# A change to a kernel

A Trainium2 kernel in raw Bass. Each change is traced through the code before it is run; then its result is given, and at the end why.

## The inputs

From the reference program:

~~~python
D_MODEL = 1024
BATCH = 1
SEQ = 512
DEPTH = 2
MEM_LEN = 256
RMS_EPS = 1e-6
POOL_GROUPS = 4
POOL_GROUP_W = D_MODEL // 16
POOL_W = POOL_GROUPS * POOL_GROUP_W
POOL_WINDOWS = (2, 4, 8, 16)
MOBA_HEADS = 4
MOBA_HD = D_MODEL // 16
MOBA_W = MOBA_HEADS * MOBA_HD
MOBA_BLOCK = 256
MOBA_TOPK = 3
MOBA_Q_CHUNK = 16
ROPE_THETA = 500000.0
ROPE_DIMS = MOBA_HD // 4
DN_HEADS = 8
DN_HD = D_MODEL // 16
DN_W = DN_HEADS * DN_HD
DN_CONV = 4
DN_CHUNK = 64
N_BRANCH = 3
OFF_POOL = 0
OFF_MOBA = OFF_POOL + POOL_W
OFF_DN_QKV = OFF_MOBA + 3 * MOBA_W
OFF_DN_BETA = OFF_DN_QKV + 3 * DN_W
OFF_DN_ALPHA = OFF_DN_BETA + DN_HEADS
OFF_DN_Z = OFF_DN_ALPHA + DN_HEADS
OFF_GATE = OFF_DN_Z + DN_W
IN_COLS = OFF_GATE + N_BRANCH * D_MODEL
XA_HEADS = 4
XA_HD = D_MODEL // 8
XA_W = XA_HEADS * XA_HD
DENSE_FF = 2816
N_EXPERTS = 8
MOE_TOPK = 2
EXPERT_FF = DENSE_FF // 2
N_DENSE = (DEPTH + 1) // 2
N_MOE = DEPTH // 2
kernel_name = "hybrid_pool_moba_gdn_moe_block"
~~~

The reference program's inputs, by name, type and shape:

~~~text
x: float32 [1, 512, 1024]
mem: float32 [1, 256, 1024]
positions: int32 [1, 512]
mix_norm_g: float32 [2, 1024]
w_in: float32 [2, 1024, 6160]
pool_w: float32 [2, 4, 64, 64]
pool_scale: float32 [2, 256]
dn_conv_w: float32 [2, 4, 1536]
dn_a_log: float32 [2, 8]
dn_dt_bias: float32 [2, 8]
dn_norm_g: float32 [2, 64]
w_up_pool: float32 [2, 256, 1024]
w_up_moba: float32 [2, 256, 1024]
w_up_dn: float32 [2, 512, 1024]
w_out: float32 [2, 1024, 1024]
xa_norm_g: float32 [2, 1024]
mem_norm_g: float32 [2, 1024]
xa_wq: float32 [2, 1024, 512]
xa_wkv: float32 [2, 1024, 1024]
xa_wo: float32 [2, 512, 1024]
ffn_norm_g: float32 [2, 1024]
dense_w_gate_up: float32 [1, 1024, 5632]
dense_w_down: float32 [1, 2816, 1024]
moe_router: float32 [1, 1024, 8]
moe_w_gate_up: float32 [1, 8, 1024, 2816]
moe_w_down: float32 [1, 8, 1408, 1024]
final_norm_g: float32 [1024]
~~~

## The kernel

This version passes the check below. Parts that the changes do not touch are left out, as marked.

~~~python
from contextlib import ExitStack
import numpy as np
import concourse.bass as bass
from concourse import mybir
F32 = mybir.dt.float32
F32R = mybir.dt.float32r
I32 = mybir.dt.int32
ALU = mybir.AluOpType
ACT = mybir.ActivationFunctionType
AX = mybir.AxisListType
P = 128
SEQ = 512
D = 1024
DEPTH = 2
MEM = 256
KT = D // P
TT = SEQ // P
RMS_EPS = 1e-6
POOL_WINDOWS = (2, 4, 8, 16)
HD = 64
PAIRS = 4
CH = 64
NC = SEQ // CH
MOBA_PAIRS = 2
XH = 4
FF = 1408
FT = FF // P
NE = 8
DENSE_PARTS = 2
UNIT = KT * P
BIG = FT * P
MIX_UNITS = 2 + 2 + MOBA_PAIRS * 2 + PAIRS * 4 + KT * 4 + KT + 4 + XH * 2 + KT // 2
LEVELS = 6
ROPE_HALF = 8
ROPE_THETA = 500000.0
NEG = -1e30
MAGIC = 12582912.0
V_MIXG, V_XAG, V_MEMG, V_FFNG, V_FING = 0, 8, 16, 24, 32
V_CONV = 40
V_POOLS = 88
V_DNG = 90
V_ALOG = 91
V_DTB = 95
V_DENSE = 99
NV = 100
C_ID, C_ONE, C_BONE, C_ROT, C_UB, C_VB = 0, 128, 256, 384, 512, 640
C_V64, C_U64, C_LOW, C_UPI, C_ID64, C_LV1 = 768, 832, 896, 960, 1024, 1088
C_LVT = 1152
C_CAUS = C_LVT + LEVELS * 64
C_CNT = C_CAUS + SEQ
C_FREQ = C_CNT + 2 * SEQ
C_RANK = C_FREQ + 1
C_EPS = C_RANK + NE
NCST = C_EPS + 1
# ... lines 55 to 92 left out
def program(nc, x_t, mem_t, pos, cst, vec, wsm, wst, wdn, out_t):
    ctx = ExitStack()
    with ctx:
        def sb(name, shape, dt=F32):
            return ctx.enter_context(nc.sbuf_tensor(name, shape, dt))
        def sem(name):
            return ctx.enter_context(nc.semaphore(name))
        X = sb("X", [P, KT, SEQ])
        h_hi = sb("h_hi", [P, KT, SEQ], F32R)
        h_lo = sb("h_lo", [P, KT, SEQ], F32R)
        C = sb("C", [P, NCST])
        vecs = sb("vecs", [P, NV])
        NSM = 2 * P + KT * 16 + KT * NE
        wsmall = sb("wsmall", [P, NSM])
        raw = sb("raw", [P, 2, BIG])
        w_hi = sb("w_hi", [P, 2, BIG], F32R)
        w_lo = sb("w_lo", [P, 2, BIG], F32R)
        ropeC = sb("ropeC", [P, SEQ])
        ropeS = sb("ropeS", [P, SEQ])
# ... lines 112 to 116 left out
        tE = sb("tE", [P, SEQ])
        B_hi = sb("B_hi", [P, FT, SEQ], F32R)
        B_lo = sb("B_lo", [P, FT, SEQ], F32R)
        AR_COLS = 11500
        with ExitStack() as same:
            def first(name, shape, dt):
                return same.enter_context(nc.sbuf_tensor(name, shape, dt))
# ... lines 124 to 128 left out
        AR = sb("AR", [P, AR_COLS])
        at = [0]
        def arena(*shape):
            n = int(np.prod(shape))
            a = AR[:, at[0]:at[0] + n]
            at[0] += n
            assert at[0] <= AR_COLS, at[0]
            if len(shape) == 2:
                return a.rearrange("p (a b) -> p a b", a=shape[0])
            if len(shape) == 3:
                return a.rearrange("p (a b c) -> p a b c", a=shape[0], b=shape[1])
            return a
        ps = ctx.enter_context(nc.psum_tensor("ps", [P, 8, SEQ], F32))
        ident = C[:, C_ID:C_ID + P]
        id64 = C[:, C_ID64:C_ID64 + CH]
        at[0] = 0
        Vt = arena(TT, 256)
        vh = arena(TT, P)
        qT = arena(SEQ)
# ... lines 148 to 163 left out
        at_cv = at[0]
        cv = arena(3, 4 + SEQ)
        end_cv, at[0] = at[0], at_cv
        XX, MT, P1 = (arena(NC, CH) for _ in range(3))
        at[0] = end_cv
        qkv = arena(3, SEQ)
        zz = arena(SEQ)
        E1, E2, A_, AT, XT = (arena(NC, CH) for _ in range(5))
        kd, kg, vb, Uu, wT, aq, oo = (arena(NC, CH) for _ in range(7))
        St = arena(CH)
        vn = arena(CH)
        ost = arena(NC)
        at[0] = 0
        cg = arena(NE, SEQ)
        lg, oh1, oh2, tt1, comb = (arena(TT, NE) for _ in range(5))
        m1, m2, m3 = (arena(TT) for _ in range(3))
        cb = arena(TT, P)
        gu = arena(SEQ)
        at[0] = 2 * KT * MEM
        xv = arena(2, XH * P)
        xvh = arena(2, P)
        xq = arena(SEQ)
        xk = arena(MEM)
        xp = arena(MEM)
        xpT = arena(2, SEQ)
        xst = arena(4)
        memx = arena(KT, MEM)
        at[0] = 0
        final = arena(KT, SEQ)
        gts = [tB, tC, tD]
        load_x = sem("load_x")
        load_mem = sem("load_mem")
        load_pos = sem("load_pos")
        load_cst = sem("load_cst")
        load_vec = sem("load_vec")
        load_sm = sem("load_sm")
        raw_full = [sem(f"raw_full{s}") for s in range(2)]
        raw_free = [sem(f"raw_free{s}") for s in range(2)]
        split_full = [sem(f"split_full{s}") for s in range(2)]
        split_free = [sem(f"split_free{s}") for s in range(2)]
        pool_own = sem("pool_own")
        act_own = sem("act_own")
        dve_own = sem("dve_own")
        acc_free = [sem(f"acc_free{s}") for s in range(2)]
        to_act = sem("to_act")
        to_dve = sem("to_dve")
        act_pe = sem("act_pe")
        dve_pe = sem("dve_pe")
        act_dve = sem("act_dve")
        dve_act = sem("dve_act")
        dve_sp = sem("dve_sp")
        store_out = sem("store_out")
        block = ctx.enter_context(nc.Block())
        @block.sync
        def _(sp):
            sp.dma_start(C[:, :], cst).then_inc(load_cst, 16)
            sp.dma_start(tA[:, :].bitcast(I32), pos.to_broadcast([P, SEQ])).then_inc(load_pos, 16)
            sp.dma_start(X[:, :, :], x_t).then_inc(load_x, 16)
            for s in range(2):
                sp.sem_inc(raw_free[s], 1)
            with sp.Fori(0, DEPTH) as lay:
                sp.wait_ge(dve_sp, 1).then_inc(dve_sp, -1)
                sp.dma_start(vecs[:, :], vec[bass.ds(lay, 1)].rearrange("a p n -> (a p) n")).then_inc(load_vec, 16)
                sp.dma_start(wsmall[:, :], wsm[bass.ds(lay, 1)].rearrange("a p n -> (a p) n")).then_inc(load_sm, 16)
                with sp.Fori(0, MIX_UNITS // 2) as i:
                    for s in range(2):
                        sp.wait_ge(raw_free[s], 1).then_inc(raw_free[s], -1)
                        sp.dma_start(raw[:, s, 0:UNIT],
                                     wst[bass.ds(lay * (MIX_UNITS + DENSE_PARTS * 2 * FT) + i * 2 + s, 1)]
                                     .rearrange("a p n -> (a p) n")).then_inc(raw_full[s], 16)
                with sp.Fori(0, lay * (NE - DENSE_PARTS) + DENSE_PARTS) as e:
                    with sp.Fori(0, FT) as i:
                        for s in range(2):
                            sp.wait_ge(raw_free[s], 1).then_inc(raw_free[s], -1)
                            sp.dma_start(raw[:, s, 0:UNIT],
                                         wst[bass.ds(lay * (MIX_UNITS + DENSE_PARTS * 2 * FT) + MIX_UNITS
                                                     + e * (2 * FT) + i * 2 + s, 1)]
                                         .rearrange("a p n -> (a p) n")).then_inc(raw_full[s], 16)
                    with sp.Fori(0, KT // 2) as i:
                        for s in range(2):
                            sp.wait_ge(raw_free[s], 1).then_inc(raw_free[s], -1)
                            sp.dma_start(raw[:, s, :],
                                         wdn[bass.ds(lay * (DENSE_PARTS * KT) + e * KT + i * 2 + s, 1)]
                                         .rearrange("a p n -> (a p) n")).then_inc(raw_full[s], 16)
            sp.wait_ge(dve_sp, 1).then_inc(dve_sp, -1)
            sp.wait_ge(dve_sp, 1).then_inc(dve_sp, -1)
            sp.dma_start(out_t, final).then_inc(store_out, 16)
            sp.wait_ge(store_out, 16)
        @block.gpsimd
        def _(pool):
            for s in range(2):
                pool.sem_inc(split_free[s], 1)
            def split(s, n):
                pool.wait_ge(raw_full[s], 16).then_inc(raw_full[s], -16)
                pool.wait_ge(split_free[s], 1).then_inc(split_free[s], -1)
                nc.gpsimd.tensor_copy(w_hi[:, s, 0:n], raw[:, s, 0:n]).then_inc(pool_own, 1)
                pool.wait_ge(pool_own, 1).then_inc(pool_own, -1)
                nc.gpsimd.tensor_tensor(w_lo[:, s, 0:n], raw[:, s, 0:n], w_hi[:, s, 0:n].bitcast(F32),
                                        ALU.subtract).then_inc(pool_own, 1)
                pool.wait_ge(pool_own, 1).then_inc(pool_own, -1)
                pool.sem_inc(raw_free[s], 1)
                pool.sem_inc(split_full[s], 1)
            with pool.Fori(0, DEPTH) as lay:
                with pool.Fori(0, MIX_UNITS // 2):
                    for s in range(2):
                        split(s, UNIT)
                with pool.Fori(0, lay * (NE - DENSE_PARTS) + DENSE_PARTS):
                    with pool.Fori(0, FT):
                        for s in range(2):
                            split(s, UNIT)
                    with pool.Fori(0, KT // 2):
                        for s in range(2):
                            split(s, BIG)
        @block.tensor
        def _(pe):
            mm = nc.tensor.matmul
            def prod3(acc, whi, wlo, xhi, xlo, start, stop):
                mm(acc, wlo, xhi, start=start, stop=False)
                mm(acc, whi, xlo, start=False, stop=False)
                return mm(acc, whi, xhi, start=False, stop=stop)
            def unit(s, hi, lo, n=SEQ, nk=KT):
                pe.wait_ge(split_full[s], 1).then_inc(split_full[s], -1)
                pe.wait_ge(acc_free[s], 1).then_inc(acc_free[s], -1)
                for k in range(nk):
                    last = prod3(ps[:, s, 0:n], w_hi[:, s, k * P:(k + 1) * P], w_lo[:, s, k * P:(k + 1) * P],
                                 hi[:, k, 0:n], lo[:, k, 0:n], k == 0, k == nk - 1)
                return last
            def sumsq(n=SEQ):
                for k in range(KT):
                    pe.wait_ge(act_pe, 1).then_inc(act_pe, -1)
                    mm(ps[:, 2, 0:n], C[:, C_ONE:C_ONE + P], (tA, tE)[k % 2][:, 0:n],
                       start=(k == 0), stop=(k == KT - 1)).then_inc(to_act, 1)
            def both(o, a, b, n):
                for h in range(2):
                    q = slice(h * HD, (h + 1) * HD)
                    last = mm(o(q), a(q), b(q), start=True, stop=True)
                return last
            def cs(n):
                return slice(n * CH, (n + 1) * CH)
            pe.wait_ge(load_cst, 16)
            for s in range(2):
                pe.sem_inc(acc_free[s], 1)
            with pe.Fori(0, DEPTH) as lay:
                pe.wait_ge(load_sm, 16).then_inc(load_sm, -16)
                sumsq()
                pe.wait_ge(dve_pe, 1).then_inc(dve_pe, -1)
                for s in range(2):
                    unit(s, h_hi, h_lo).then_inc(to_dve, 1)
                for b in range(2):
                    pe.wait_ge(dve_pe, 1).then_inc(dve_pe, -1)
                    mm(ps[:, 2 + b, :], wsmall[:, b * P:(b + 1) * P], (tB, tC)[b][:, :],
                       start=True, stop=True).then_inc(to_dve, 1)
                for s in range(2):
# ... lines 317 to 319 left out
                    for t in range(TT):
                        for k in range(4):
                            last = prod3(ps[:, 2 + t, 0:256], h_hi[:, 4 * s + k, t * P:(t + 1) * P],
                                         h_lo[:, 4 * s + k, t * P:(t + 1) * P],
                                         w_hi[:, s, k * 256:(k + 1) * 256], w_lo[:, s, k * 256:(k + 1) * 256],
                                         s == 0 and k == 0, s == 1 and k == 3)
                    last.then_inc(to_act, 1)
                pe.wait_ge(act_pe, 1).then_inc(act_pe, -1)
                with pe.Fori(0, MOBA_PAIRS):
                    for s in range(2):
# ... lines 330 to 334 left out
                    for h in range(2):
                        q = slice(h * HD, (h + 1) * HD)
                        for t in range(TT):
# ... lines 338 to 343 left out
                            last.then_inc(to_act, 1)
                            pe.wait_ge(act_pe, 1).then_inc(act_pe, -1)
                            for k in range(nk):
                                last = mm(ps[q, 5, t * P:(t + 1) * P], vh[:, k, q], pT[:, k, :],
# ... lines 348 to 355 left out
                last.then_inc(to_act, 1)
                pe.wait_ge(act_pe, 1).then_inc(act_pe, -1)
                for n in range(NC):
                    for h in range(2):
# ... lines 360 to 365 left out
                mm(ps[:, 2, 128:160], C[:, C_BONE:C_BONE + P], tok[:, 0, :], start=True, stop=True).then_inc(to_act, 1)
                pe.wait_ge(act_pe, 1).then_inc(act_pe, -1)
                with pe.Fori(0, PAIRS):
                    for u in range(4):
                        unit(u % 2, h_hi, h_lo).then_inc(to_dve if u < 3 else to_act, 1)
                    for u in range(2):
                        pe.wait_ge(act_pe, 1).then_inc(act_pe, -1)
                        mm(ps[:, 2 + u, :], C[:, C_BONE:C_BONE + P], (tA, tE)[u][:, :], start=True, stop=True).then_inc(to_act, 1)
                    pe.wait_ge(dve_pe, 1).then_inc(dve_pe, -1)
# ... lines 375 to 378 left out
                    Q, K, V = (qkv[:, i, :] for i in range(3))
# ... lines 380 to 389 left out
                    for l in range(1, LEVELS):
# ... lines 391 to 393 left out
                        last.then_inc(to_act, 1)
                        pe.wait_ge(act_pe, 1).then_inc(act_pe, -1)
                        for n in range(NC):
                            both(lambda q: ps[q, 3, cs(n)], lambda q: XT[q, n, :], lambda q: P1[q, n, :], CH)
# ... lines 398 to 403 left out
                    last.then_inc(to_act, 1)
                    pe.wait_ge(act_pe, 1).then_inc(act_pe, -1)
                    for n in range(NC):
                        both(lambda q: ps[q, 4, 0:CH], lambda q: wT[q, n, :], lambda q: St[q, :], CH).then_inc(to_dve, 1)
# ... lines 408 to 417 left out
                with pe.Fori(0, KT):
# ... lines 419 to 422 left out
                    for br, (k0, k1) in enumerate(((0, 2), (2, 4), (4, 8))):
                        for k in range(k0, k1):
                            last = prod3(ps[:, 2 + br, :], w_hi[:, 1, k * P:(k + 1) * P], w_lo[:, 1, k * P:(k + 1) * P],
                                         B_hi[:, k, :], B_lo[:, k, :], k == k0, k == k1 - 1)
                    last.then_inc(to_dve, 1)
# ... lines 428 to 435 left out
                for u in range(4):
                    s = u % 2
                    pe.wait_ge(split_full[s], 1).then_inc(split_full[s], -1)
                    for t in range(2):
                        for k in range(2):
                            last = prod3(ps[:, 4 + t, :], N_hi[:, 2 * u + k, t * P:(t + 1) * P],
                                         N_lo[:, 2 * u + k, t * P:(t + 1) * P],
                                         w_hi[:, s, k * SEQ:(k + 1) * SEQ], w_lo[:, s, k * SEQ:(k + 1) * SEQ],
                                         u == 0 and k == 0, u == 3 and k == 1)
                    last.then_inc(to_act, 1)
                pe.wait_ge(act_pe, 1).then_inc(act_pe, -1)
                with pe.Fori(0, XH):
                    unit(0, h_hi, h_lo).then_inc(to_dve, 1)
                    unit(1, N_hi, N_lo, MEM).then_inc(to_dve, 1)
                    pe.wait_ge(dve_pe, 1).then_inc(dve_pe, -1)
                    for t in range(TT):
# ... lines 452 to 455 left out
                        last.then_inc(to_act, 1)
                        pe.wait_ge(act_pe, 1).then_inc(act_pe, -1)
                    for k in range(2):
                        last = mm(ps[:, 5, :], xvh[:, k, :], xpT[:, k, :], start=(k == 0), stop=(k == 1))
                    last.then_inc(to_dve, 1)
                    pe.wait_ge(dve_pe, 1).then_inc(dve_pe, -1)
                with pe.Fori(0, KT // 4):
                    for s in range(2):
                        pe.wait_ge(split_full[s], 1).then_inc(split_full[s], -1)
                        pe.wait_ge(acc_free[s], 1).then_inc(acc_free[s], -1)
                        for j in range(2):
                            for k in range(4):
                                c = (j * 4 + k) * P
                                last = prod3(ps[:, (s, 2 + s)[j], :], w_hi[:, s, c:c + P], w_lo[:, s, c:c + P],
                                             B_hi[:, k, :], B_lo[:, k, :], k == 0, k == 3)
                        last.then_inc(to_dve, 1)
# ... lines 472 to 475 left out
                        c = 2 * P + KT * 16 + k * NE
                        for part in (h_lo, h_hi):
                            last = mm(ps[:, 4 + t, 0:NE], part[:, k, t * P:(t + 1) * P].bitcast(F32), wsmall[:, c:c + NE],
                                      start=(k == 0 and part is h_lo), stop=(k == KT - 1 and part is h_hi))
                last.then_inc(to_dve, 1)
                with pe.Fori(0, NE):
                    pe.wait_ge(dve_pe, 1).then_inc(dve_pe, -1)
                    for t in range(TT):
                        last = mm(ps[:, 3, t * P:(t + 1) * P], cb[:, t, :], ident, start=True, stop=True)
                    last.then_inc(to_dve, 1)
                pe.wait_ge(dve_pe, 1).then_inc(dve_pe, -1)
                with pe.Fori(0, lay * (NE - DENSE_PARTS) + DENSE_PARTS):
                    with pe.Fori(0, FT):
                        unit(0, h_hi, h_lo).then_inc(to_act, 1)
                        unit(1, h_hi, h_lo).then_inc(to_dve, 1)
                    pe.wait_ge(dve_pe, 1).then_inc(dve_pe, -1)
                    with pe.Fori(0, KT // 2):
                        for s in range(2):
                            unit(s, B_hi, B_lo, nk=FT).then_inc(to_dve, 1)
            sumsq()
        @block.scalar
        def _(act):
            def fn(out, in_, f, *posts, **kw):
                nc.scalar.activation(out, in_, f, **kw).then_inc(act_own, 1)
                act.wait_ge(act_own, 1).then_inc(act_own, -1)
                for p in posts:
                    act.sem_inc(p, 1)
            def rsqrt(out, in_, scale, *posts):
                fn(out, in_, ACT.Ln, scale=scale, bias=C[0:out.shape[0], C_EPS:C_EPS + 1])
                fn(out, out, ACT.Exp, *posts, scale=-0.5)
            def norm(src, n=SEQ):
                for k in range(KT):
                    if k >= 2:
                        act.wait_ge(to_act, 1).then_inc(to_act, -1)
                    fn((tA, tE)[k % 2][:, 0:n], src[:, k, 0:n], ACT.Square, act_pe)
                for _ in range(2):
                    act.wait_ge(to_act, 1).then_inc(to_act, -1)
                rsqrt(rinv[:, 0:n], ps[:, 2, 0:n], 1.0 / D, act_dve)
            act.wait_ge(load_cst, 16)
            act.wait_ge(load_x, 16)
            for t in (ropeC, ropeS):
                act.wait_ge(dve_act, 1).then_inc(dve_act, -1)
                fn(t[:, :], t[:, :], ACT.Sin, act_dve)
            with act.Fori(0, DEPTH) as lay:
                act.wait_ge(dve_act, 1).then_inc(dve_act, -1)
                norm(X)
                for s in range(2):
                    act.wait_ge(to_act, 1).then_inc(to_act, -1)
                    act.sem_inc(split_free[s], 1)
                fn(Vt, ps[:, 2:6, 0:256], ACT.Copy, act_pe)
                with act.Fori(0, MOBA_PAIRS):
                    for h in range(2):
                        for t in range(TT):
                            nk = t + 1
                            act.wait_ge(dve_act, 1).then_inc(dve_act, -1)
                            fn(pr[:, 0:nk * P], sc[:, 0:nk * P], ACT.Exp, act_dve, bias=stat[:, 0:1], accum_out=stat[:, 1:2])
                            act.wait_ge(to_act, 1).then_inc(to_act, -1)
                            fn(pT[:, 0:nk, :].rearrange("p a b -> p (a b)"), ps[:, 4, 0:nk * P], ACT.Copy, act_pe)
                act.wait_ge(to_act, 1).then_inc(to_act, -1)
                fn(baT[0:16, :], ps[0:16, 2, :], ACT.Copy, act_pe)
                act.wait_ge(dve_act, 1).then_inc(dve_act, -1)
                fn(spl[:, 0], spl[:, 0], ACT.Exp)
                fn(spl[:, 0], spl[:, 0], ACT.Ln, bias=C[:, C_ONE:C_ONE + 1])
                fn(ealog, vecs[:, V_ALOG:V_ALOG + PAIRS], ACT.Exp)
                fn(spl[:, 1], ba[:, 0], ACT.Exp, act_dve, scale=-1.0)
                act.wait_ge(to_act, 1).then_inc(to_act, -1)
                fn(tok[:, 3, :], ps[:, 2, 0:32], ACT.Exp)
                fn(tok[:, 4, :], ps[:, 2, 64:96], ACT.Exp)
                fn(tok[:, 5, :], ps[:, 2, 128:160], ACT.Exp, act_pe, act_dve)
                with act.Fori(0, PAIRS):
                    for u in range(3):
                        act.wait_ge(dve_act, 1).then_inc(dve_act, -1)
                        fn(qkv[:, u, :], (tB, tC, tD)[u][:, :], ACT.Silu)
                        if u < 2:
                            fn((tA, tE)[u][:, :], qkv[:, u, :], ACT.Square, act_pe)
                    act.wait_ge(to_act, 1).then_inc(to_act, -1)
                    act.sem_inc(split_free[1], 1)
                    fn(zz, ps[:, 1, :], ACT.Silu, acc_free[1])
                    for u in range(2):
                        act.wait_ge(to_act, 1).then_inc(to_act, -1)
                        rsqrt((tA, tE)[u][:, :], ps[:, 2 + u, :], 1.0, act_dve)
                    act.wait_ge(to_act, 1).then_inc(to_act, -1)
                    fn(E1.rearrange("p a b -> p (a b)"), ps[:, 4, :], ACT.Exp)
                    fn(E2.rearrange("p a b -> p (a b)"), ps[:, 5, :], ACT.Exp, act_dve)
                    for l in range(1, LEVELS):
                        act.wait_ge(to_act, 1).then_inc(to_act, -1)
                        fn(P1.rearrange("p a b -> p (a b)"), ps[:, 2, :], ACT.Copy, act_pe)
                    act.wait_ge(to_act, 1).then_inc(to_act, -1)
                    fn(Uu.rearrange("p a b -> p (a b)"), ps[:, 2, :], ACT.Copy)
                    fn(wT.rearrange("p a b -> p (a b)"), ps[:, 3, :], ACT.Copy, act_pe)
                    act.wait_ge(dve_act, 1).then_inc(dve_act, -1)
                    rsqrt(ost, ost, 1.0 / HD, act_dve)
                with act.Fori(0, KT):
                    act.wait_ge(dve_act, 1).then_inc(dve_act, -1)
                    for b, s in enumerate((0, 1, 0)):
                        act.wait_ge(to_act, 1).then_inc(to_act, -1)
                        act.sem_inc(split_free[s], 1)
                        fn(gts[b][:, :], ps[:, s, :], ACT.Sigmoid, acc_free[s], act_dve)
                act.wait_ge(dve_act, 1).then_inc(dve_act, -1)
                act.wait_ge(dve_act, 1).then_inc(dve_act, -1)
                act.dma_start(memx, mem_t).then_inc(load_mem, 16)
                norm(X)
                act.wait_ge(load_mem, 16).then_inc(load_mem, -16)
                norm(memx, MEM)
                for u in range(4):
                    act.wait_ge(to_act, 1).then_inc(to_act, -1)
                    act.sem_inc(split_free[u % 2], 1)
                fn(xv, ps[:, 4:6, :], ACT.Copy, act_pe)
                with act.Fori(0, XH):
                    for t in range(TT):
                        act.wait_ge(dve_act, 1).then_inc(dve_act, -1)
                        fn(xp, ps[:, 3, 0:MEM], ACT.Exp, act_dve, bias=xst[:, 0:1], scale=float(P) ** -0.5,
                           accum_out=xst[:, 1:2])
                        act.wait_ge(to_act, 1).then_inc(to_act, -1)
                        fn(xpT[:, :, t * P:(t + 1) * P], ps[:, 4, 0:MEM].rearrange("p (a b) -> p a b", a=2), ACT.Copy, act_pe)
                act.wait_ge(dve_act, 1).then_inc(dve_act, -1)
                norm(X)
                act.wait_ge(dve_act, 1).then_inc(dve_act, -1)
                fn(m3, m3, ACT.Exp, act_dve)
                with act.Fori(0, lay * (NE - DENSE_PARTS) + DENSE_PARTS):
                    with act.Fori(0, FT):
                        act.wait_ge(to_act, 1).then_inc(to_act, -1)
                        act.sem_inc(split_free[0], 1)
                        act.wait_ge(dve_act, 1).then_inc(dve_act, -1)
                        fn(gu, ps[:, 0, :], ACT.Silu, acc_free[0], act_dve)
                act.wait_ge(dve_act, 1).then_inc(dve_act, -1)
            act.wait_ge(dve_act, 1).then_inc(dve_act, -1)
            norm(X)
        @block.vector
        def _(dve):
            V = nc.vector
            def v(ins, *posts):
                ins.then_inc(dve_own, 1)
                dve.wait_ge(dve_own, 1).then_inc(dve_own, -1)
                for p in posts:
                    dve.sem_inc(p, 1)
            def parts(src, hi, lo, *posts):
                v(V.tensor_copy(hi, src))
                v(V.tensor_tensor(lo, src, hi.bitcast(F32), ALU.subtract), *posts)
            def tile_of(t, i):
                return t[:, bass.ds(i, 1), :].rearrange("p a n -> p (a n)")
            def norm(src, g, hi, lo, n=SEQ):
                dve.wait_ge(act_dve, 1).then_inc(act_dve, -1)
                for k in range(KT):
                    tmp = (tB, tC)[k % 2][:, 0:n]
                    v(V.scalar_tensor_tensor(out=tmp, in0=src[:, k, 0:n], scalar=vecs[:, g + k:g + k + 1],
                                             in1=rinv[:, 0:n], op0=ALU.mult, op1=ALU.mult))
                    parts(tmp, hi[:, k, 0:n], lo[:, k, 0:n])
                dve.sem_inc(dve_pe, 1)
            def rows(col, w):
                return C[:, None, col:col + w].to_broadcast([P, NC, w])
            def chan(i):
                return tk[:, i, :, None].to_broadcast([P, NC, CH])
            dve.wait_ge(load_cst, 16)
            dve.wait_ge(load_pos, 16)
            v(V.tensor_copy(tB[:, :], tA[:, :].bitcast(I32)))
            v(V.tensor_scalar(tB[:, :], tB[:, :], C[:, C_FREQ:C_FREQ + 1], None, ALU.mult))
            v(V.tensor_scalar(tC[:, :], tB[:, :], float(1 / (2 * np.pi)), MAGIC, ALU.mult, ALU.add))
            v(V.tensor_scalar(tC[:, :], tC[:, :], MAGIC, None, ALU.subtract))
            c1 = 6.28125
            c2 = float(np.float32(np.round((2 * np.pi - c1) * 2 ** 22) / 2 ** 22))
            c3 = float(2 * np.pi - c1 - c2)
            for c in (c1, c2, c3):
                v(V.scalar_tensor_tensor(out=tB[:, :], in0=tC[:, :], scalar=-c, in1=tB[:, :], op0=ALU.mult, op1=ALU.add))
            v(V.tensor_scalar(tC[:, :], tB[:, :], float(np.pi / 2), None, ALU.add))
            v(V.tensor_scalar(tD[:, :], tC[:, :], float(np.pi), -2 * float(np.pi), ALU.is_gt, ALU.mult))
            v(V.tensor_tensor(tC[:, :], tC[:, :], tD[:, :], ALU.add))
            for t, src in ((ropeC, tC), (ropeS, tB)):
                v(V.tensor_scalar(t[:, :], src[:, :], 3.14159, -3.14159, ALU.min, ALU.max), dve_act)
            for _ in range(2):
                dve.wait_ge(act_dve, 1).then_inc(act_dve, -1)
            dve.sem_inc(dve_act, 1)
            dve.sem_inc(dve_sp, 1)
            with dve.Fori(0, DEPTH) as lay:
                dve.wait_ge(load_vec, 16).then_inc(load_vec, -16)
                norm(X, V_MIXG, h_hi, h_lo)
                for b in range(2):
                    v(V.memset(px[b][:, 0:16], 0.0))
                    v(V.memset(pw[b][:, 0:16], 0.0))
                    dve.wait_ge(to_dve, 1).then_inc(to_dve, -1)
                    dve.sem_inc(split_free[b], 1)
                    v(V.tensor_copy(px[b][:, 16:], ps[:, b, :]), acc_free[b])
                def shifted(o, i, sh, rows=slice(0, P)):
                    v(V.tensor_tensor(o[rows, :], i[rows, 16:], i[rows, 16 - sh:16 + SEQ - sh], ALU.add))
                lo_half, hi_half = slice(0, HD), slice(HD, P)
                for b, out in ((0, tB), (1, tC)):
                    shifted(pw[0][:, 16:], px[b], 1)
                    if b == 1:
                        shifted(pw[1][:, 16:], pw[0], 2)
                        shifted(pw[0][:, 16:], pw[1], 4)
                    v(V.tensor_copy(out[lo_half, :], pw[0][lo_half, 16:]))
                    shifted(out[:, :], pw[0], (2, 8)[b], hi_half)
                    v(V.tensor_tensor(out[:, :], out[:, :], C[:, C_CNT + b * SEQ:C_CNT + (b + 1) * SEQ], ALU.mult))
                    v(V.tensor_tensor(out[:, :], out[:, :], px[b][:, 16:], ALU.subtract), dve_pe)
                for b in range(2):
                    dve.wait_ge(to_dve, 1).then_inc(to_dve, -1)
                    v(V.tensor_scalar(tD[:, :], ps[:, 2 + b, :], vecs[:, V_POOLS + b:V_POOLS + b + 1], None, ALU.mult))
                    parts(tD[:, :], B_hi[:, b, :], B_lo[:, b, :])
                dve.sem_inc(dve_pe, 1)
                with dve.Fori(0, MOBA_PAIRS) as j:
                    for s in range(2):
                        dve.wait_ge(to_dve, 1).then_inc(to_dve, -1)
                        dve.sem_inc(split_free[s], 1)
                        v(V.tensor_copy((qT, kT)[s], ps[:, s, :]), acc_free[s], dve_pe)
                    for s in range(2):
                        dve.wait_ge(to_dve, 1).then_inc(to_dve, -1)
                        x = (qT, kT)[s]
                        v(V.tensor_tensor(tB[:, :], ps[:, 2 + s, :], ropeS[:, :], ALU.mult))
                        v(V.tensor_tensor(x, x, ropeC[:, :], ALU.mult))
                        v(V.tensor_tensor(x, x, tB[:, :], ALU.add))
                    v(V.tensor_copy(vh, Vt[:, :, bass.ds(j * P, P)]), dve_pe)
                    for h in range(2):
                        for t in range(TT):
# ... lines 689 to 715 left out
                with dve.Fori(0, PAIRS) as j:
# ... lines 717 to 722 left out
                    for u in range(3):
                        dve.wait_ge(to_dve, 1).then_inc(to_dve, -1)
                        dve.sem_inc(split_free[u % 2], 1)
                        v(V.tensor_copy(cv[:, u, 4:], ps[:, u % 2, :]), acc_free[u % 2])
                        y = (tB, tC, tD)[u][:, :]
# ... lines 728 to 743 left out
                    def bank(b):
                        return ps[:, b, :].rearrange("p (a b) -> p a b", a=NC)
# ... lines 746 to 782 left out
                with dve.Fori(0, KT) as n:
                    dve.wait_ge(to_dve, 1).then_inc(to_dve, -1)
                    dve.sem_inc(split_free[1], 1)
                    for b in range(3):
                        dve.wait_ge(act_dve, 1).then_inc(act_dve, -1)
# ... lines 788 to 791 left out
                with dve.Fori(0, KT // 2) as i:
                    for s in range(2):
                        dve.wait_ge(to_dve, 1).then_inc(to_dve, -1)
                        dve.sem_inc(split_free[s], 1)
                        x = tile_of(X, i * 2 + s)
                        v(V.tensor_tensor(x, x, ps[:, s, :], ALU.add), acc_free[s])
# ... lines 798 to 800 left out
                with dve.Fori(0, XH) as h:
                    dve.wait_ge(to_dve, 1).then_inc(to_dve, -1)
                    dve.sem_inc(split_free[0], 1)
                    v(V.tensor_copy(xq, ps[:, 0, :]), acc_free[0])
                    dve.wait_ge(to_dve, 1).then_inc(to_dve, -1)
                    dve.sem_inc(split_free[1], 1)
                    v(V.tensor_copy(xk, ps[:, 1, 0:MEM]), acc_free[1])
                    v(V.tensor_copy(xvh, xv[:, :, bass.ds(h * P, P)]), dve_pe)
                    for t in range(TT):
                        dve.wait_ge(to_dve, 1).then_inc(to_dve, -1)
# ... lines 811 to 817 left out
                with dve.Fori(0, KT // 4) as i:
                    for s in range(2):
                        dve.wait_ge(to_dve, 1).then_inc(to_dve, -1)
                        dve.sem_inc(split_free[s], 1)
                        for jj in range(2):
                            x = tile_of(X, i * 4 + 2 * s + jj)
# ... lines 824 to 829 left out
                def spread(m):
                    return m[:, :, None].to_broadcast([P, TT, NE])
                def best(m, oh):
                    v(V.tensor_reduce(m, lg, AX.X, ALU.max))
                    v(V.tensor_tensor(tt1, lg, spread(m), ALU.is_ge))
                    v(V.tensor_tensor(tt1, tt1, rank, ALU.mult))
                    v(V.tensor_reduce(m3, tt1, AX.X, ALU.max))
                    v(V.tensor_tensor(oh, tt1, spread(m3), ALU.is_ge))
# ... lines 838 to 856 left out
                with dve.Fori(0, lay * (NE - DENSE_PARTS) + DENSE_PARTS) as e:
                    with dve.Fori(0, FT) as i:
                        dve.wait_ge(act_dve, 1).then_inc(act_dve, -1)
                        dve.wait_ge(to_dve, 1).then_inc(to_dve, -1)
                        dve.sem_inc(split_free[1], 1)
                        v(V.tensor_tensor(tB[:, :], gu, ps[:, 1, :], ALU.mult), acc_free[1], dve_act)
                        v(V.tensor_tensor(tB[:, :], tB[:, :], tile_of(cg, e), ALU.mult))
                        parts(tB[:, :], tile_of(B_hi, i), tile_of(B_lo, i))
                    dve.sem_inc(dve_pe, 1)
                    with dve.Fori(0, KT // 2) as i:
                        for s in range(2):
                            dve.wait_ge(to_dve, 1).then_inc(to_dve, -1)
                            dve.sem_inc(split_free[s], 1)
                            x = tile_of(X, i * 2 + s)
                            v(V.tensor_tensor(x, x, ps[:, s, :], ALU.add), acc_free[s])
                dve.sem_inc(dve_act, 1)
                dve.sem_inc(dve_sp, 1)
            dve.wait_ge(act_dve, 1).then_inc(act_dve, -1)
            for k in range(KT):
                v(V.scalar_tensor_tensor(out=final[:, k, :], in0=X[:, k, :],
                                         scalar=vecs[:, V_FING + k:V_FING + k + 1],
                                         in1=rinv[:, :], op0=ALU.mult, op1=ALU.mult))
            dve.sem_inc(dve_sp, 1)
def by_partition(w):
    return w.reshape(w.shape[0] // P, P, w.shape[1]).transpose(1, 0, 2)
def tiles(w, n_out):
    a = by_partition(w)
    k, n = a.shape[1], w.shape[1]
    a = a.reshape(P, k, n // (P * n_out), n_out, P).transpose(2, 0, 3, 1, 4)
    return a.reshape(n // (P * n_out), P, n_out * k * P)
def rows_first(w, k):
    a = by_partition(w)
    n = w.shape[1]
    return a.reshape(P, a.shape[1] // k, k, n).transpose(1, 0, 2, 3).reshape(-1, P, k * n)
# ... lines 891 to 909 left out
def ffn_streams(w_gate_up, w_down, e):
    ff = w_gate_up.shape[1] // 2
    c = slice(e * FF, (e + 1) * FF)
    gate, up = tiles(w_gate_up[:, 0:ff][:, c], 1), tiles(w_gate_up[:, ff:][:, c], 1)
    return [x[j:j + 1] for j in range(FT) for x in (gate, up)], tiles(w_down[c], 1)
def kernel(**inputs):
    import concourse.bacc as bacc
# ... lines 917 to 945 left out
    arrays = {
# ... lines 947 to 951 left out
        "wsm": small,
        "wst": np.concatenate(stream, axis=0),
        "wdn": np.concatenate(down, axis=0),
    }
    arrays = {k: np.ascontiguousarray(v) for k, v in arrays.items()}
    args = [nc.dram_tensor(k, v.shape, mybir.dt.from_np(v.dtype), kind="ExternalInput").ap() for k, v in arrays.items()]
    out = nc.dram_tensor("out_t", (P, KT, SEQ), F32, kind="ExternalOutput").ap()
# ... lines 959 to 963 left out
~~~

## The check

Each version is built for the chip and then run in the instruction-level simulator with its race detector on. The run must end, and the outputs must be finite and agree with the reference within bounds. A version can fail by a data race, a semaphore race, a deadlock, NaN or inf, wrong values, a read of memory that it has not written, or a refusal by the build. The simulator fills memory that was never written with NaN and refuses most reads of bytes that still belong to an earlier tile.

## Change 1, to the kernel above

~~~diff
--- before.py
+++ after.py
@@ -199,6 +199,7 @@
         load_sm = sem("load_sm")
         raw_full = [sem(f"raw_full{s}") for s in range(2)]
         raw_free = [sem(f"raw_free{s}") for s in range(2)]
+        hi_full = [sem(f"hi_full{s}") for s in range(2)]
         split_full = [sem(f"split_full{s}") for s in range(2)]
         split_free = [sem(f"split_free{s}") for s in range(2)]
         pool_own = sem("pool_own")
@@ -245,19 +246,17 @@
                             sp.dma_start(raw[:, s, :],
                                          wdn[bass.ds(lay * (DENSE_PARTS * KT) + e * KT + i * 2 + s, 1)]
                                          .rearrange("a p n -> (a p) n")).then_inc(raw_full[s], 16)
+            for s in range(2):
+                sp.wait_ge(raw_free[s], 1).then_inc(raw_free[s], -1)
+                sp.dma_start(raw[:, s, 0:UNIT], wst[0:1].rearrange("a p n -> (a p) n")).then_inc(raw_full[s], 16)
             sp.wait_ge(dve_sp, 1).then_inc(dve_sp, -1)
             sp.wait_ge(dve_sp, 1).then_inc(dve_sp, -1)
             sp.dma_start(out_t, final).then_inc(store_out, 16)
             sp.wait_ge(store_out, 16)
         @block.gpsimd
         def _(pool):
-            for s in range(2):
-                pool.sem_inc(split_free[s], 1)
-            def split(s, n):
-                pool.wait_ge(raw_full[s], 16).then_inc(raw_full[s], -16)
-                pool.wait_ge(split_free[s], 1).then_inc(split_free[s], -1)
-                nc.gpsimd.tensor_copy(w_hi[:, s, 0:n], raw[:, s, 0:n]).then_inc(pool_own, 1)
-                pool.wait_ge(pool_own, 1).then_inc(pool_own, -1)
+            def rest(s, n):
+                pool.wait_ge(hi_full[s], 1).then_inc(hi_full[s], -1)
                 nc.gpsimd.tensor_tensor(w_lo[:, s, 0:n], raw[:, s, 0:n], w_hi[:, s, 0:n].bitcast(F32),
                                         ALU.subtract).then_inc(pool_own, 1)
                 pool.wait_ge(pool_own, 1).then_inc(pool_own, -1)
@@ -266,14 +265,14 @@
             with pool.Fori(0, DEPTH) as lay:
                 with pool.Fori(0, MIX_UNITS // 2):
                     for s in range(2):
-                        split(s, UNIT)
+                        rest(s, UNIT)
                 with pool.Fori(0, lay * (NE - DENSE_PARTS) + DENSE_PARTS):
                     with pool.Fori(0, FT):
                         for s in range(2):
-                            split(s, UNIT)
+                            rest(s, UNIT)
                     with pool.Fori(0, KT // 2):
                         for s in range(2):
-                            split(s, BIG)
+                            rest(s, BIG)
         @block.tensor
         def _(pe):
             mm = nc.tensor.matmul
@@ -511,7 +510,15 @@
                 for _ in range(2):
                     act.wait_ge(to_act, 1).then_inc(to_act, -1)
                 rsqrt(rinv[:, 0:n], ps[:, 2, 0:n], 1.0 / D, act_dve)
+            def high(s, n=UNIT):
+                act.wait_ge(raw_full[s], 16).then_inc(raw_full[s], -16)
+                act.wait_ge(split_free[s], 1).then_inc(split_free[s], -1)
+                nc.scalar.activation(w_hi[:, s, 0:n], raw[:, s, 0:n], ACT.Copy).then_inc(hi_full[s], 1)
+            for s in range(2):
+                act.sem_inc(split_free[s], 1)
             act.wait_ge(load_cst, 16)
+            for s in range(2):
+                high(s)
             act.wait_ge(load_x, 16)
             for t in (ropeC, ropeS):
                 act.wait_ge(dve_act, 1).then_inc(dve_act, -1)
@@ -520,10 +527,16 @@
                 act.wait_ge(dve_act, 1).then_inc(dve_act, -1)
                 norm(X)
                 for s in range(2):
+                    high(s)
+                for s in range(2):
                     act.wait_ge(to_act, 1).then_inc(to_act, -1)
                     act.sem_inc(split_free[s], 1)
-                fn(Vt, ps[:, 2:6, 0:256], ACT.Copy, act_pe)
+                    if s == 1:
+                        fn(Vt, ps[:, 2:6, 0:256], ACT.Copy, act_pe)
+                    high(s)
                 with act.Fori(0, MOBA_PAIRS):
+                    for s in range(2):
+                        high(s)
                     for h in range(2):
                         for t in range(TT):
                             nk = t + 1
@@ -544,6 +557,7 @@
                 fn(tok[:, 5, :], ps[:, 2, 128:160], ACT.Exp, act_pe, act_dve)
                 with act.Fori(0, PAIRS):
                     for u in range(3):
+                        high(u % 2)
                         act.wait_ge(dve_act, 1).then_inc(dve_act, -1)
                         fn(qkv[:, u, :], (tB, tC, tD)[u][:, :], ACT.Silu)
                         if u < 2:
@@ -551,6 +565,7 @@
                     act.wait_ge(to_act, 1).then_inc(to_act, -1)
                     act.sem_inc(split_free[1], 1)
                     fn(zz, ps[:, 1, :], ACT.Silu, acc_free[1])
+                    high(1)
                     for u in range(2):
                         act.wait_ge(to_act, 1).then_inc(to_act, -1)
                         rsqrt((tA, tE)[u][:, :], ps[:, 2 + u, :], 1.0, act_dve)
@@ -571,6 +586,11 @@
                         act.wait_ge(to_act, 1).then_inc(to_act, -1)
                         act.sem_inc(split_free[s], 1)
                         fn(gts[b][:, :], ps[:, s, :], ACT.Sigmoid, acc_free[s], act_dve)
+                        high(s)
+                    high(1)
+                with act.Fori(0, KT // 2):
+                    for s in range(2):
+                        high(s)
                 act.wait_ge(dve_act, 1).then_inc(dve_act, -1)
                 act.wait_ge(dve_act, 1).then_inc(dve_act, -1)
                 act.dma_start(memx, mem_t).then_inc(load_mem, 16)
@@ -580,24 +600,41 @@
                 for u in range(4):
                     act.wait_ge(to_act, 1).then_inc(to_act, -1)
                     act.sem_inc(split_free[u % 2], 1)
-                fn(xv, ps[:, 4:6, :], ACT.Copy, act_pe)
+                    if u == 3:
+                        fn(xv, ps[:, 4:6, :], ACT.Copy, act_pe)
+                    high(u % 2)
                 with act.Fori(0, XH):
+                    for s in range(2):
+                        high(s)
                     for t in range(TT):
                         act.wait_ge(dve_act, 1).then_inc(dve_act, -1)
                         fn(xp, ps[:, 3, 0:MEM], ACT.Exp, act_dve, bias=xst[:, 0:1], scale=float(P) ** -0.5,
                            accum_out=xst[:, 1:2])
                         act.wait_ge(to_act, 1).then_inc(to_act, -1)
                         fn(xpT[:, :, t * P:(t + 1) * P], ps[:, 4, 0:MEM].rearrange("p (a b) -> p a b", a=2), ACT.Copy, act_pe)
+                with act.Fori(0, KT // 4):
+                    for s in range(2):
+                        high(s)
                 act.wait_ge(dve_act, 1).then_inc(dve_act, -1)
                 norm(X)
                 act.wait_ge(dve_act, 1).then_inc(dve_act, -1)
                 fn(m3, m3, ACT.Exp, act_dve)
                 with act.Fori(0, lay * (NE - DENSE_PARTS) + DENSE_PARTS):
-                    with act.Fori(0, FT):
+                    def hidden(n):
                         act.wait_ge(to_act, 1).then_inc(to_act, -1)
                         act.sem_inc(split_free[0], 1)
                         act.wait_ge(dve_act, 1).then_inc(dve_act, -1)
                         fn(gu, ps[:, 0, :], ACT.Silu, acc_free[0], act_dve)
+                        for s in range(2):
+                            high(s, n)
+                    with act.Fori(0, FT - 1):
+                        hidden(UNIT)
+                    hidden(BIG)
+                    with act.Fori(0, KT // 2 - 1):
+                        for s in range(2):
+                            high(s, BIG)
+                    for s in range(2):
+                        high(s, UNIT)
                 act.wait_ge(dve_act, 1).then_inc(dve_act, -1)
             act.wait_ge(dve_act, 1).then_inc(dve_act, -1)
             norm(X)
~~~

### Trace

1. The diff, hunk by hunk.
 - New semaphores `hi_full[0]` and `hi_full[1]`.
 - SP: after the layer loop, two further DMAs of `wst[0:1]` into `raw[:, s, 0:UNIT]`, each after `raw_free[s]`, incrementing `raw_full[s]`.
 - Pool: the initial `split_free` increments, the waits on `raw_full` and `split_free`, and the `w_hi` copy are removed. `split` becomes `rest`, which waits on `hi_full[s]`. Three calls are renamed.
 - ACT: new `high(s, n)` waits `raw_full[s]` and `split_free[s]`, writes `w_hi[:, s, 0:n]` from `raw`, increments `hi_full[s]`. ACT now seeds `split_free` and calls `high(0)`, `high(1)` between the `load_cst` and `load_x` waits.
 - ACT: further `high` calls in the layer start, V part, MOBA loop, PAIRS loop, KT loop, a new KT // 2 loop, the `xv` part, the XH loop, a new KT // 4 loop, and the expert loop, which is cut into `hidden` FT - 1 times, `hidden(BIG)`, a KT // 2 - 1 loop and two UNIT calls.

2. `high` as an instruction. `nc.scalar.activation(w_hi[:, s, 0:n], raw[:, s, 0:n], ACT.Copy)` reads fp32 SBUF and writes float32r SBUF; the ScalarE page lists a plain copy among this engine's work, and SBUF operands are allowed. BIG is 11 * 128 = 1408 elements, inside the page's 64K free limit. `raw` is written by SP's DMA, whose full 16 is waited for. The operands are in order.

3. `hi_full`: can Pool read `w_hi` too early? The increment hangs on the activation itself, so it fires on completion. Pool then reads `raw` and `w_hi`, waits `pool_own`, and only then gives `raw_free[s]` and `split_full[s]`. A second `high(s)` needs `raw_full[s]` again, which needs SP, which needs that `raw_free[s]`. So at most one `hi_full[s]` is outstanding, and `raw` is not refilled under either reader.

4. `split_free[s]` is raised by DVE and ACT and waited for by ACT only. Can two increments be open at once? Each after the seed follows PE's consumption of one unit in slot s, and the next consumption needs `split_full[s]`, hence a `high(s)` that took the former token. One token per slot at any time.

5. Counts per layer. MIX_UNITS = 2 + 2 + 4 + 16 + 32 + 8 + 4 + 8 + 4 = 80, 40 per slot. In the loops the `high` calls run one unit ahead per slot: 2 after the norm, 2 in the V part, 4 in MOBA, 16 in PAIRS, 32 in KT, 8 in KT // 2, 4 for `xv`, 8 in XH, 4 in KT // 4, total 80. Per expert: FT = 11 `hidden` calls give 22 highs, of which the last 2 are BIG for the first down pair; then 3 * 2 BIG and 2 UNIT: 30 = 22 + 8. Slots match, for instance KT with 0, 1, 0, 1. The prologue adds 2, which SP's two extra DMAs balance at the end. The counts agree.

6. Is a `high` placed before a release that ACT itself must bring about? In PAIRS, `high(u % 2)` needs DVE's release, which precedes DVE's conv and thus the `dve_act` ACT waits for next. In KT, the trailing `high(1)` needs DVE's release after the mix unit, which comes before its `act_dve` waits. In MOBA and XH, DVE releases both slots before the softmax work. The parts left out inside these loops are not needed for what follows.

7. The layer turn. The last two UNIT highs of layer 0 need raw units of layer 1. SP waits first at `sp.wait_ge(dve_sp, 1)`, which DVE raises at the layer's end, after the down units; those weights are already loaded, so DVE gets there without ACT. It then releases `dve_sp`, SP loads, ACT goes on. That turn is free of a cycle.

8. The same question for the first entry, where the prologue runs. ACT's order is now:
 `act.wait_ge(load_cst, 16)`
 `for s in range(2): high(s)`
 `act.wait_ge(load_x, 16)`
 then, for `ropeC` and `ropeS`, `dve_act` and `fn(t[:, :], t[:, :], ACT.Sin, act_dve)`.
 `high(0)` begins with `act.wait_ge(raw_full[0], 16)`. Who raises `raw_full[0]` first? On SP, printed whole: the DMAs of C, pos and X, two `sem_inc(raw_free[s], 1)`, then `with sp.Fori(0, DEPTH) as lay:` whose first line is `sp.wait_ge(dve_sp, 1).then_inc(dve_sp, -1)`. Only after it come `vecs`, `wsmall` and the first `raw` DMA.

9. Who raises `dve_sp` first? DVE computes the angles, raises `dve_act` twice with the clipped `ropeC` and `ropeS`, then runs
 `for _ in range(2): dve.wait_ge(act_dve, 1).then_inc(act_dve, -1)`
 `dve.sem_inc(dve_act, 1)`
 `dve.sem_inc(dve_sp, 1)`.
 Those two `act_dve` come from ACT's two `Sin` calls, which stand behind `high(0)`. Values at the stop: `raw_full[0]` 0, `split_free[0]` 1, `dve_act` 2, `act_dve` 0, `dve_sp` 0.

10. Could something else break the ring? `dve_sp` is waited for 2 times in the layer loop and 2 after it, 4 in all; the printed increments are 1 in the preamble, 2 at layer ends, 1 at the end, 4 in all, so no unseen one is owed. Anything DVE does later is behind its blocked wait in any case. The new SP DMAs stand after the layer loop, so they cannot feed `raw_full[0]` either. `act_dve` is raised only by ACT. Pool waits on `hi_full[0]`, and PE on `act_pe` or `load_sm`; neither raises `raw_full`, `act_dve` or `dve_sp`. The ring ACT → SP → DVE → ACT is closed. In the former kernel Pool alone sat in the `raw_full` wait, so ACT reached the Sin calls.

11. Weighing. Slot hazards, token counts and the layer turn close. The prologue ring of steps 8 to 10 is met on every schedule, before any matmul and before any output, since it depends only on program order within the three engines. No race or wrong value can be reached before it. The forecast is a hang at the start: ACT waits on `raw_full[0]`, SP on `dve_sp`, DVE on `act_dve`.

Verdict before the run: it deadlocks (chance of passing: 2 in 100).

### Result

The version deadlocked.

~~~text
DeadlockException: Deadlock detected!
simulate(): machine quiescent with 5 timeline(s) still parked — deadlock:
  Core 0: ACT waits for SP, SP waits for DVE, DVE waits for ACT.
  The program has branches, so an instruction said to be still to come may never run.
  Core 0: ACT is stuck at I-1854 (EventSemaphore, just before kernel.py:516): raw_full0 (Sem106) is 0 and must be >= 16. SP I-89 (DMACopy, kernel.py:232) would add 16, but comes 10 instructions after I-62, where SP is stuck; 3 more instructions would add to it.
  Core 0: SP is stuck at I-62 (EventSemaphore, just before kernel.py:227): dve_sp (Sem127) is 0 and must be >= 1. DVE I-2509 (EventSemaphore) would add 1, but comes 3 instructions after I-2506, where DVE is stuck; 2 more instructions would add to it.
  Core 0: DVE is stuck at I-2506 (EventSemaphore, just after kernel.py:681): act_dve (Sem125) is 0 and must be >= 1. ACT I-1864 (EventSemaphore, just before kernel.py:498) would add 1, but comes 11 instructions after I-1854, where ACT is stuck; 30 more instructions would add to it.
  Core 0: PL is stuck at I-197 (EventSemaphore, just before kernel.py:260): hi_full0 (Sem110) is 0 and must be >= 1. ACT I-1856 (Activation, kernel.py:516) would add 1, but comes 3 instructions after I-1854, where ACT is stuck; 16 more instructions would add to it.
  Core 0: PE is stuck at I-266 (EventSemaphore, just before kernel.py:293): load_sm (Sem105) is 0 and must be >= 16. SP I-72 (DMACopy, kernel.py:228) would add 16, but comes 4 instructions after I-62, where SP is stuck.
~~~

## Trying a fix

Steps 8 to 10 found it: raw_full0 stays 0 for ACT, dve_sp 0 for SP, act_dve 0 for DVE. The prologue `high(s)` pair set it off. A repair keeps both calls before the layer loop but runs the two `Sin` calls first.

~~~diff
--- before.py
+++ after.py
@@ -518,10 +518,10 @@
                 act.sem_inc(split_free[s], 1)
             act.wait_ge(load_cst, 16)
-            for s in range(2):
-                high(s)
             act.wait_ge(load_x, 16)
             for t in (ropeC, ropeS):
                 act.wait_ge(dve_act, 1).then_inc(dve_act, -1)
                 fn(t[:, :], t[:, :], ACT.Sin, act_dve)
+            for s in range(2):
+                high(s)
             with act.Fori(0, DEPTH) as lay:
                 act.wait_ge(dve_act, 1).then_inc(dve_act, -1)
~~~

Both `act_dve` increments now precede the `raw_full` waits, so DVE can raise `dve_sp` and SP can load the first two units. `high` counts and slot order stay as they were: 80 per layer, 30 per expert, and 2 ahead. The later calls, which the hang hid, each wait for a release that DVE or ACT reaches first, as far as the printed lines show. A wait in a left-out part or the float32r write by ACT remains the risk; a pass is likely. Chance of passing: 88 in 100.

The patched version passed the check.

The pass bears out the new place of the two calls and, in the simulator, the counts and later waits that the forecast left at risk; the patched version was not run on a chip. The patch cures the ring by order alone, adds no wait and keeps the whole change. It gives up no overlap that the failing version could have had: as printed, SP loads no weights until both `Sin` calls are done.

## Why change 1 failed

The rule is program order within each engine: an engine that waits holds back every later instruction of its own queue, so no increment that the wait depends on may stand there. It comes from the code. Before the change Pool alone waited on `raw_full`, so ACT reached the `Sin` calls. A chip would hang too: the Trainium skill's page on debugging hangs lists unsatisfiable semaphore waits as a cause (not run).

The trace in hindsight. The forecast was right, and by the real cause: steps 8 to 10 decided it, and they hold against the message.

Step 10 left PE "on `act_pe` or `load_sm`"; the message settles `load_sm`. Recounted, the sums hold: 80 `high` calls per layer, 22 + 8 = 30 per expert, and 4 waits and 4 increments of `dve_sp`.

The loop counts of step 5 and the layer turn of step 7 were never reached in the failing run. The patched version keeps those lines and passed, which supports them in the simulator only. Step 6 passes over left-out loop lines.

To carry over. When a wait moves to another engine's queue, follow the first trip before the loops: list what that engine must still do after the wait, and check that the increment it waits for does not depend on any of it.
